# A change to a kernel

A Trainium2 kernel in raw Bass. Each change is traced through the code before it is run; then its result is given, and at the end why.

## The inputs

From the reference program:

~~~python
D_MODEL = 1024
BATCH = 1
SEQ = 1024
DEPTH = 1
HEAD_DIM = 64
BLOCK = 128
WINDOW = 128
A_Q_HEADS = 8
A_KV_HEADS = 2
A_GROUP = A_Q_HEADS // A_KV_HEADS
B_HEADS = 8
N_BRANCHES = 2
ROPE_THETA = 10000.0
RMS_EPS = 1e-6
_ffn_raw = (8 * D_MODEL + 2) // 3
D_FF = ((_ffn_raw + 255) // 256) * 256
A_Q_W = A_Q_HEADS * HEAD_DIM
A_KV_W = A_KV_HEADS * HEAD_DIM
B_W = B_HEADS * HEAD_DIM
GATE_W = N_BRANCHES * D_MODEL
IN_SPLITS = [A_Q_W, A_KV_W, A_KV_W, B_W, B_W, B_W, B_HEADS, GATE_W]
IN_OFFSETS = list(np.cumsum(IN_SPLITS)[:-1])
IN_W = int(sum(IN_SPLITS))
N_ADA = 6
kernel_name = "hybrid_swa_sink_fox_gated_block"
_drawn_inputs = setup_inputs
def setup_inputs(seed: int = 0) -> dict:
    key = jax.random.key(seed)
    ks = jax.random.split(key, 20)
    f32 = jnp.float32
    nrm = lambda k, shape, s: jax.random.normal(k, shape, f32) * s
    x = nrm(ks[0], (BATCH, SEQ, D_MODEL), 1.0)
    c = nrm(ks[1], (BATCH, D_MODEL), 1.0)
    positions = jnp.broadcast_to(jnp.arange(SEQ, dtype=jnp.int32), (BATCH, SEQ))
    w_ada = nrm(ks[2], (DEPTH, D_MODEL, N_ADA * D_MODEL), 0.5 * D_MODEL ** -0.5)
    b_ada = nrm(ks[3], (DEPTH, N_ADA * D_MODEL), 0.01)
    g_pre_mix = 1.0 + nrm(ks[4], (DEPTH, D_MODEL), 0.05)
    g_post_mix = 1.0 + nrm(ks[5], (DEPTH, D_MODEL), 0.05)
    w_in = nrm(ks[6], (DEPTH, D_MODEL, IN_W), D_MODEL ** -0.5)
    b_f = 1.0 + nrm(ks[7], (DEPTH, B_HEADS), 0.1)
    sinks = nrm(ks[8], (DEPTH, A_Q_HEADS), 0.5)
    w_branch_a = nrm(ks[9], (DEPTH, A_Q_W, D_MODEL), A_Q_W ** -0.5)
    w_branch_b = nrm(ks[10], (DEPTH, B_W, D_MODEL), B_W ** -0.5)
    w_out = nrm(ks[11], (DEPTH, D_MODEL, D_MODEL), D_MODEL ** -0.5)
    g_pre_ffn = 1.0 + nrm(ks[12], (DEPTH, D_MODEL), 0.05)
    g_post_ffn = 1.0 + nrm(ks[13], (DEPTH, D_MODEL), 0.05)
    w_ffn_in = nrm(ks[14], (DEPTH, D_MODEL, 2 * D_FF), D_MODEL ** -0.5)
    w_ffn_out = nrm(ks[15], (DEPTH, D_FF, D_MODEL), D_FF ** -0.5)
    return {"x": x, "c": c, "positions": positions, "w_ada": w_ada, "b_ada": b_ada,
            "g_pre_mix": g_pre_mix, "g_post_mix": g_post_mix, "w_in": w_in, "b_f": b_f,
            "sinks": sinks, "w_branch_a": w_branch_a, "w_branch_b": w_branch_b,
            "w_out": w_out, "g_pre_ffn": g_pre_ffn, "g_post_ffn": g_post_ffn,
            "w_ffn_in": w_ffn_in, "w_ffn_out": w_ffn_out}
def setup_inputs(seed=0):
    import zlib
    import numpy as np
    out = dict(_drawn_inputs(seed))
    spreads = {}
    factors = {'b_ada': 3.299, 'b_f': 4.09, 'sinks': 8.0, 'g_post_ffn': 2.702}
    for name, (base, spread) in spreads.items():
        noise = np.random.default_rng([zlib.crc32(name.encode()), seed]).standard_normal(out[name].shape)
        drawn = base * np.exp(spread * noise) if base else spread * noise
        out[name] = __import__('jax').numpy.asarray(drawn.astype(out[name].dtype))
    for name, factor in factors.items():
        out[name] = (out[name] * factor).astype(out[name].dtype)
    return out
~~~

## The kernel

This version passes the check below. Parts that the changes do not touch are left out, as marked.

~~~python
from contextlib import ExitStack
import math
import concourse.bass as bass
from concourse import mybir
F32 = mybir.dt.float32
F32R = mybir.dt.float32r
BF16 = mybir.dt.bfloat16
I32 = mybir.dt.int32
ALU = mybir.AluOpType
ACT = mybir.ActivationFunctionType
P = 128
HALF = 64
NT = 512
EPS = 1e-6
BIG = 3.0e38
MASKED = -1.0e30
ROUND = 1.5 * 2.0 ** 23
TURN = (6.28125, 0.0019350051879882812, 3.019813448190689e-07, 1.0253376273028358e-11)
PI_BELOW = 3.1415925
BR_BANK = (4, 5, 6, 3)
TERMS = ((0, 0), (0, 1), (1, 0))
def hybrid_layer(nc, x, c, positions, w_ada, b_ada, g_pre_mix, g_post_mix, w_in, b_f, sinks,
                 w_branch_a, w_branch_b, w_out, g_pre_ffn, g_post_ffn, w_ffn_in, w_ffn_out,
                 inv_freq, out):
    S, D = x.shape[1], x.shape[2]
    NTOK = S // P
    KD = D // P
    CH = S // NT
    FT = w_ffn_out.shape[1] // P
    DFF = FT * P
    HD = HALF
    A_Q, A_KV, B_H = sinks.shape[1], 2, b_f.shape[1]
    C_QA = 0
    C_KA = C_QA + A_Q * HD
    C_VA = C_KA + A_KV * HD
    C_QB = C_VA + A_KV * HD
    C_KB = C_QB + B_H * HD
    C_VB = C_KB + B_H * HD
    C_F = C_VB + B_H * HD
    C_G = C_F + B_H
    VB_W, VA_W = B_H * HD, A_KV * HD
    WV = VB_W + B_H + VA_W
    SM = 1.0 / math.sqrt(HD)
    assert (S, D, HD, VB_W, A_Q, B_H) == (1024, 1024, 64, 512, 8, 8)
    oT_dram = nc.dram_tensor("oT_dram", (8, P, S), F32, kind="Internal").ap()
    x1_dram = nc.dram_tensor("x1_dram", (NTOK, P, D), F32, kind="Internal").ap()
    ncum_dram = nc.dram_tensor("ncum_dram", (B_H, S), F32, kind="Internal").ap()
    base = (nc.sbuf_base + 63) // 64 * 64
    KB = 1024
    def at(name, off, shape, dt=F32):
        return nc.alloc_sbuf_tensor_at(name, shape, dt, offset=base + off)
    cursor = [0]
    def small(name, shape, dt=F32):
        size = 2 if dt == BF16 else 4
        for n in shape[1:]:
            size *= n
        o = cursor[0]
        cursor[0] += (size + 31) // 32 * 32
        return at(name, o, shape, dt)
# ... lines 60 to 66 left out
    adac = small("adac", [P, 48])
    a_mix = small("a_mix", [P, KD])
    a_ffn = small("a_ffn", [P, KD])
# ... lines 70 to 79 left out
    ssq = small("ssq", [P, 32])
# ... lines 81 to 85 left out
    rms = small("rms", [P, 32])
    rstd = small("rstd", [P, 32])
    P_END = (cursor[0] + 63) // 64 * 64
    H0 = P_END
    W0 = H0 + 64 * KB
    R0 = W0 + 24 * KB
    R_SIZE = nc.sbuf_usable_end - base - R0
    assert R_SIZE >= int(128.5 * KB), R_SIZE
    act_hl = [at(f"act_{s}", H0 + i * 32 * KB, [P, KD, S], F32R) for i, s in enumerate(("hi", "lo"))]
    wraw = at("wraw", W0, [P, 2, KD, P])
    w_hl = [at(f"w_{s}", W0 + (1 + i) * 8 * KB, [P, 2, KD, P], F32R) for i, s in enumerate(("hi", "lo"))]
    CS = 72 * KB + 8 * KD * WV
# ... lines 98 to 126 left out
    adaraw = at("adaraw", R0 + CS - 8 * KB, [P, 2, KD, P])
    ada_acc2 = at("ada_acc2", R0 + CS, [P, 2, P])
    grow = at("grow", R0 + CS, [P, 2, D])
    woraw = at("woraw", R0 + CS + 8 * KB, [P, 2, D])
    xr = at("xr", R0 + 64 * KB, [P, 2, D])
    x1 = at("x1", R0 + 72 * KB, [P, 2, D])
    xn = at("xn", R0 + 80 * KB, [P, 4, D])
    htmp2 = at("htmp2", R0 + 96 * KB, [P, 2, NT])
    junk2 = at("junk2", R0 + 100 * KB, [P, D])
    diag = at("diag", R0 + 96 * KB, [P, 4, P])
    act_ff = at("act_ff", R0, [P, FT, S])
    sl = at("sl", R0 + CS - 8 * KB, [P, 4, NT])
    w2raw = at("w2raw", R0 + 88 * KB, [P, 2, NT])
    w2_hl = [at(f"w2_{s}", R0 + (92 + 4 * i) * KB, [P, 2, NT], F32R) for i, s in enumerate(("hi", "lo"))]
    ah_hl = [at(f"ah_{s}", H0 + 8 * i * KB, [P, 2, S], F32R) for i, s in enumerate(("hi", "lo"))]
    y0 = at("y0", H0 + 16 * KB, [P, NTOK, NT])
    x1r = at("x1r", H0 + 32 * KB, [P, 4, D])
    fin = at("fin", H0 + 48 * KB, [P, 2, D])
    junk3 = at("junk3", H0 + 56 * KB, [P, D])
    PAIRS = 8
    NU = PAIRS * NTOK * 2
    def parts(u):
        return u // 16, (u % 16) // 2, u % 2
    def width(u):
        p, i, _ = parts(u)
        return P * (min(i + 1, 2) if p < 4 else i + 1)
    def first_block(u):
        p, i, _ = parts(u)
        return max(i - 1, 0) if p < 4 else 0
    def scores_slot(u):
        return s_sb[:, u % 3] if u % 3 < 2 else s_sb2[:, :]
    def v_of(u, blk, lo):
        p, _, h = parts(u)
        v = va_hl[:, blk, h] if p < 4 else vb_hl[:, blk, 2 * (p - 4) + h]
        return v[:, 0] if lo else v.rearrange("p a d -> p (a d)")
# ... lines 162 to 176 left out
    chunks = [(0, 0, k_hl, 1, "rope"), (0, 1, k_hl, 1, "rope"), (1, 0, q_hl, 0, "rope"), (1, 1, q_hl, 0, "rope")]
    CUM_STEP = 2
    mm_at = {u: [] for u in range(NU)}
    evac_at = {u: [] for u in range(NU)}
    chunk_bank = [0, 1, 2, 3]
    q_chunk = {0: (2, 3)}
    for p in range(PAIRS - 1):
        if p < 3:
            q_chunk[p + 1] = (len(chunks), len(chunks) + 1)
            for ch in range(CH):
                for s in range(8):
                    mm_at[16 * p + 8 * ch + s].append((len(chunks), 3 * s, 3 * s + 3))
                for part in range(4):
                    evac_at[16 * p + 8 * ch + 8 + part].append((len(chunks), part))
                chunk_bank.append(2 * ((len(chunks) + 1) % 2))
                chunks.append((p + 2, ch, q_hl, (p + 1) % 2, "rope"))
        else:
            q_chunk[p + 1] = (len(chunks) + 2, len(chunks) + 3)
            for j in range(4):
                steps = 4 if p == 3 or j == 0 else 3
                per = 3 * KD // steps
                for s in range(steps):
                    mm_at[16 * p + 4 * j + s].append((len(chunks), per * s, per * s + per))
# ... lines 200 to 202 left out
    N_ROPE = 10
    N_ATT = 13
    N_BR = 3 * KD
    N_FF = N_ATT + N_BR
    N_ADA = 4 * KD
    def h_bank(g):
        return g % 4 if g < 2 * KD else 2 + g % 2
    def y_bank(t):
        return (0, 2, 4, 6, 0, 4, 6, 0)[t]
    with ExitStack() as ctx:
        PS = ctx.enter_context(nc.psum_tensor("PS", [P, 8, NT], F32))
        def sem(name):
            return ctx.enter_context(nc.semaphore(name))
        par_in, bc_in = sem("par_in"), sem("bc_in")
        x_in = [sem("x_in0"), sem("x_in1")]
        ada_in = [sem("ada_in0"), sem("ada_in1")]
        ada2_in = [sem("ada2_in0"), sem("ada2_in1")]
        wv_in = [sem(f"wv_in{k}") for k in range(KD)]
        w_in_s = [sem("w_in_s0"), sem("w_in_s1")]
# ... lines 222 to 226 left out
        xt_ready, h_hi, h_tmp, h_lo = sem("xt_ready"), sem("h_hi"), sem("h_tmp"), sem("h_lo")
        ssq_ok, var_ok, rms_ok, rstd_ok, xn_ok = (sem("ssq_ok"), sem("var_ok"), sem("rms_ok"), sem("rstd_ok"),
                                                  sem("xn_ok"))
# ... lines 230 to 234 left out
        w_hi_ok, w_split = sem("w_hi_ok"), sem("w_split")
# ... lines 236 to 242 left out
        ob_in, ob_hi_ok, ob_split = sem("ob_in"), sem("ob_hi_ok"), sem("ob_split")
        g_ready, g_done = sem("g_ready"), sem("g_done")
        br_ready, br_taken, merged_ok = sem("br_ready"), sem("br_taken"), sem("merged_ok")
        wo_in = [sem("wo_in0"), sem("wo_in1")]
        wo_hi_ok, wo_split, m_hi_ok, m_split = sem("wo_hi_ok"), sem("wo_split"), sem("m_hi_ok"), sem("m_split")
        gcol_ok, diag_ok, grow_ready, grow_ok = sem("gcol_ok"), sem("diag_ok"), sem("grow_ready"), sem("grow_ok")
        xr_in = [sem("xr_in0"), sem("xr_in1")]
        x1_out = [sem("x1_out0"), sem("x1_out1")]
        y_ready, y_sq, y_var, y_rms = sem("y_ready"), sem("y_sq"), sem("y_var"), sem("y_rms")
        y_taken, x1_ok, x1_sq, x1_var, x1_rms, x1_rstd = (sem("y_taken"), sem("x1_ok"), sem("x1_sq"), sem("x1_var"),
                                                          sem("x1_rms"), sem("x1_rstd"))
        ff_ready, silu_ok, ff_ok = sem("ff_ready"), sem("silu_ok"), sem("ff_ok")
        w2_in = [sem("w2_in0"), sem("w2_in1")]
        w2_hi_ok, w2_split = sem("w2_hi_ok"), sem("w2_split")
        ah_hi_ok, ah_split, ah_used = sem("ah_hi_ok"), sem("ah_split"), sem("ah_used")
        z_ready, z_taken, z_sq, z_var, z_rms, fin_ok = (sem("z_ready"), sem("z_taken"), sem("z_sq"), sem("z_var"),
                                                        sem("z_rms"), sem("fin_ok"))
        x1r_in = [sem(f"x1r_in{i}") for i in range(4)]
        done = [sem("done0"), sem("done1")]
        block = ctx.enter_context(nc.Block())
# ... lines 263 to 271 left out
        UNIT = 48
        @block.sync
        def _(sp):
# ... lines 275 to 296 left out
            for n in range(N_ATT):
                if n >= 2:
                    sp.wait_ge(w_split, n - 1)
                if n == 0:
                    sp.dma_start(wraw[:, 0], w_in_v[:, :, C_KA:C_KA + P]).then_inc(w_in_s[0], UNIT)
                elif n < 5:
                    for f, col in enumerate((C_QA + (n - 1) * HD, C_QA + (n + 3) * HD)):
                        sp.dma_start(wraw[:, n % 2, :, f * HD:(f + 1) * HD],
                                     w_in_v[:, :, col:col + HD]).then_inc(w_in_s[n % 2], 16 + 16 * f)
                else:
                    col = (C_KB, C_QB)[(n - 5) % 2] + (n - 5) // 2 * P
                    sp.dma_start(wraw[:, n % 2], w_in_v[:, :, col:col + P]).then_inc(w_in_s[n % 2], UNIT)
                if n > 5 and n % 2 == 0:
                    p = 4 + (n - 5) // 2
                    slot = 1 - p % 2
                    if p == 4:
                        sp.wait_ge(cum_taken, CH)
                        sp.dma_start(ncum_dram, ncum[:, :]).then_inc(cum_out, 16)
                        sp.wait_ge(cum_out, 16)
# ... lines 316 to 322 left out
            with sp.Fori(1, KD // 2 + 1) as it:
                for mm in range(2):
                    col = it * (2 * P) + (mm - 2) * P
                    for j in range(3):
                        n = N_ATT + 3 * mm + j
                        src = w_in_v[:, :, bass.ds(col + (C_G + j * D), P)] if j < 2 else None
                        sp.wait_ge(w_split, it * 6 + (n - 1 - 6))
                        if j < 2:
                            sp.dma_start(wraw[:, n % 2], src)\
                                .then_inc(w_in_s[n % 2], UNIT)
                        else:
                            for f in range(2):
# ... lines 335 to 385 left out
        def _(pool):
            step = [0]
            def link(ins):
                step[0] += 1
                ins.then_inc(pool_step, 1)
                pool.wait_ge(pool_step, step[0])
# ... lines 392 to 411 left out
            def take_wait():
                pool.tensor_tensor(scratch[:, :], ones[:, 0:1], ones[:, 0:1], ALU.mult)
            def split_unit(slot, loads, n, att=False):
                pool.wait_ge(w_in_s[slot], loads)
                if not att:
                    take_wait()
                pool.tensor_copy(w_hl[0][:, slot], wraw[:, slot]).then_inc(w_hi_ok, 1)
                pool.wait_ge(w_hi_ok, n + 1)
                pool.tensor_tensor(w_hl[1][:, slot], wraw[:, slot], w_hl[0][:, slot].bitcast(F32), ALU.subtract)\
                    .then_inc(w_split, 1)
            def split_att(n):
                if n >= 2:
                    pool.wait_ge(proj_ready, 2 * (n - 1))
                split_unit(n % 2, UNIT * (n // 2 + 1), n, att=True)
            def rope_chunk(j):
                n, ch, dst, slot, _ = chunks[j]
                cols = slice(ch * NT, (ch + 1) * NT)
                pool.wait_ge(proj_taken, j + 1)
                pool.tensor_tensor(rope_a[:, :], rope_a[:, :], rope_b[:, :], ALU.add).then_inc(rope_sum, 1)
                pool.wait_ge(rope_sum, j + 1)
                if j >= 4:
                    pool.wait_ge(s_ready, 16 * (n - 2))
                pool.tensor_copy(dst[0][:, slot, cols], rope_a[:, :]).then_inc(rope_hi, 1)
                pool.wait_ge(rope_hi, j + 1)
                pool.tensor_tensor(dst[1][:, slot, cols], rope_a[:, :], dst[0][:, slot, cols].bitcast(F32),
                                   ALU.subtract).then_inc(rope_done, 1)
            split_att(0)
            split_att(1)
# ... lines 440 to 443 left out
            for n in range(7, N_ATT):
                split_att(n)
            pool.wait_ge(proj_ready, len(chunks))
            with pool.Fori(0, KD // 2) as it:
                for mm in range(2):
# ... lines 449 to 451 left out
                            pool.wait_ge(g_ready, it * 8 + (4 * mm + 4))
                        elif r == 1:
                            pool.wait_ge(br_ready, it * 8 + (4 * mm + 4))
                        else:
                            pool.wait_ge(g_ready, it * 8 + (4 * mm + 6))
                        split_unit(n % 2, it * (3 * UNIT) + UNIT * (n // 2 + 1), it * 6 + n)
            for n, last_use in ((N_FF, g_ready), (N_FF + 1, br_ready)):
                pool.wait_ge(last_use, 4 + 4 * KD)
                split_unit(n % 2, UNIT * (n // 2 + 1), n)
            for t in range(NTOK):
                if t >= 4:
                    pool.wait_ge(xt_ready, 3 * KD)
                pool.wait_ge(x1_rstd, t + 1)
                pool.tensor_scalar(xn[:, t % 4], x1[:, t % 2], rstd[:, 16 + t:17 + t], None, ALU.mult).then_inc(xn_ok, 1)
            with pool.Fori(0, FT - 1) as it:
                for j in range(2):
                    n = N_FF + 2 + j
                    pool.wait_ge(ff_ready, it * 4 + (2 * j + 2))
                    split_unit(n % 2, it * UNIT + UNIT * (n // 2 + 1), it * 2 + n)
            for half in range(2):
                with pool.Fori(0, FT // 2) as it:
                    for j in range(2):
                        i0 = FT * half + j
                        pool.wait_ge(w2_in[j], it * 16 + 16 * (FT // 2 * half + 1))
                        pool.wait_ge(ah_used, it * 2 + (i0 + 1))
                        take_wait()
# ... lines 478 to 482 left out
        def _(act):
            def norm_rows(half):
                act.wait_ge(x_in[half], 64)
                for t in range(4 * half, 4 * half + 4):
                    nc.scalar.activation(junk[:, :], xin[:, t], ACT.Square, accum_out=ssq[:, t:t + 1]).then_inc(ssq_ok, 1)
                    act.wait_ge(ssq_ok, t + 1)
                act.wait_ge(var_ok, half + 1)
                nc.scalar.activation(rms[:, 4 * half:4 * half + 4], var[:, 4 * half:4 * half + 4], ACT.Sqrt)\
                    .then_inc(rms_ok, 1)
                act.wait_ge(rstd_ok, half + 1)
                for t in range(4 * half, 4 * half + 4):
                    ins = nc.scalar.activation(xin[:, t], xin[:, t], ACT.Copy, scale=rstd[:, t:t + 1])
                ins.then_inc(xn_ok, 1)
            def h_hi_part(g, scale, shift):
                act.wait_ge(xt_ready, g + 1)
                k, half = g % KD, g // KD % 2
                nc.scalar.activation(act_hl[0][:, k, half * NT:(half + 1) * NT], PS[:, h_bank(g)], ACT.Identity,
                                     bias=shift[:, k:k + 1], scale=scale[:, k:k + 1]).then_inc(h_hi, 1)
            def v_hi_part(t):
                act.wait_ge(v_ready, 2 * t + 1)
                nc.scalar.activation(va_hl[:, t, :, 0, :], PS[:, 7, B_H:B_H + VA_W].rearrange("p (h d) -> p h d", h=A_KV),
                                     ACT.Copy).then_inc(v_hi_ok, 1)
                act.wait_ge(v_ready, 2 * t + 2)
                nc.scalar.activation(vb_hl[:, t, :, 0, :], PS[:, 5 + t % 2, 0:VB_W].rearrange("p (h d) -> p h d", h=B_H),
                                     ACT.Copy).then_inc(v_hi_ok, 1)
# ... lines 508 to 525 left out
            def exps(u):
                w = width(u) + (u < 64)
                act.wait_ge(s_taken, u + 1)
                if u >= 8:
                    act.wait_ge(rden_ok, (u - 8) // 2 + 1)
                probs = scores_slot(u)[:, 0:w]
                nc.scalar.activation(probs, probs, ACT.Exp, bias=nmax[:, u % 8:u % 8 + 1],
                                     scale=-1.0, accum_out=den[:, u % 8:u % 8 + 1]).then_inc(p_ready, 1)
            def group_hi(g, slot, n):
                act.wait_ge(grp_ready, g + 1)
                if slot >= 4:
                    act.wait_ge(pv_done, slot - 3)
                nc.scalar.activation(pt_hl[0][:, slot % 4, 0:n], PS[:, 5 + g % 2, 0:n], ACT.Copy).then_inc(grp_hi, 1)
            def out_tile(tile):
                g = o_group[tile]
                act.wait_ge(grp_ready, g + 1)
                if tile >= 4:
                    act.wait_ge(o_out[tile % 4], 16 * (tile // 4))
                nc.scalar.activation(ostage[:, tile % 4], PS[:, 5 + g % 2, 0:P], ACT.Copy).then_inc(grp_hi, 1)
                return g
            def send_tile(tile):
                act.wait_ge(grp_hi, o_group[tile] + 1)
                p, i = tile // NTOK, tile % NTOK
                act.dma_start(oT_dram[p, :, i * P:(i + 1) * P], ostage[:, tile % 4]).then_inc(o_out[tile % 4], 16)
# ... lines 550 to 573 left out
            def gate(m4, m2, j):
                act.wait_ge(g_ready, m4 + (j + 5))
                act.wait_ge(merged_ok, m2 + (j % 2 + 1))
                nc.scalar.activation(sg[:, j], PS[:, j], ACT.Sigmoid).then_inc(g_done, 1)
            def outputs_hi(p):
                nc.scalar.activation(ob_hl[0][:, p], merged[:, p], ACT.Copy).then_inc(ob_hi_ok, 1)
# ... lines 580 to 586 left out
            def merged_hi(k, half):
                cols = slice(half * NT, (half + 1) * NT)
                nc.scalar.activation(act_hl[0][:, k, cols], merged[:, k, cols], ACT.Copy).then_inc(m_hi_ok, 1)
            act.wait_ge(br_ready, 4 + 4 * KD)
            act.wait_ge(merged_ok, 2 + 2 * KD)
# ... lines 592 to 596 left out
                merged_hi(k, 1)
            for i in range(2):
                for hb in range(2):
                    act.wait_ge(grow_ready, 2 * i + hb + 1)
                    nc.scalar.activation(grow[:, i, hb * NT:(hb + 1) * NT], PS[:, 6 + hb], ACT.Copy).then_inc(grow_ok, 1)
            def y_squares(t):
                b = y_bank(t)
                act.wait_ge(y_ready, t + 1)
                if t > 0:
                    act.wait_ge(x1_sq, t)
                else:
                    act.wait_ge(m_split, 2 * KD)
                nc.scalar.activation(junk2[:, :], PS[:, b:b + 2].rearrange("p a n -> p (a n)"), ACT.Square,
                                     accum_out=ssq[:, 8 + t:9 + t]).then_inc(y_sq, 1)
                act.wait_ge(y_var, t + 1)
                nc.scalar.activation(rms[:, 8 + t:9 + t], var[:, 8 + t:9 + t], ACT.Sqrt).then_inc(y_rms, 1)
            def x1_squares(t):
                act.wait_ge(x1_ok, t + 1)
                nc.scalar.activation(junk2[:, :], x1[:, t % 2], ACT.Square, accum_out=ssq[:, 16 + t:17 + t])\
                    .then_inc(x1_sq, 1)
                act.wait_ge(x1_var, t + 1)
                nc.scalar.activation(rms[:, 16 + t:17 + t], var[:, 16 + t:17 + t], ACT.Sqrt).then_inc(x1_rms, 1)
            for t in range(NTOK):
                y_squares(t)
                x1_squares(t)
                if t in (4, 7):
                    for k in range(KD):
                        h_hi_part(KD * (2 + (t - 4) // 3) + k, a_ffn, adac[:, 3 * KD:4 * KD])
            with act.Fori(0, FT // 2) as it:
                for ff in range(2):
                    for ch in range(CH):
                        act.wait_ge(ff_ready, it * 8 + (4 * ff + ch + 1))
                        act.wait_ge(ff_ok, it * 4 + (2 * ff + ch + 1))
                        nc.scalar.activation(sl[:, 2 * ff + ch], PS[:, 4 * ff + ch], ACT.Silu).then_inc(silu_ok, 1)
            act.wait_ge(ff_ready, 4 * FT)
            act.wait_ge(ff_ok, 4 + 2 * FT)
            for half in range(2):
                with act.Fori(0, FT // 2) as it:
                    for j in range(2):
                        act.wait_ge(ah_used, it * 2 + (FT * half + j + 1))
                        nc.scalar.activation(ah_hl[0][:, j], act_ff[:, bass.ds(it * 2 + j, 1), :]
                                             .rearrange("p a n -> p (a n)"), ACT.Copy).then_inc(ah_hi_ok, 1)
                if half == 0:
# ... lines 640 to 645 left out
            for t in range(NTOK):
                act.wait_ge(z_ready, NTOK + t + 1)
                act.wait_ge(z_sq, NTOK + t)
                nc.scalar.activation(junk3[:, 0:NT], PS[:, t], ACT.Square, accum_out=ssq_b[:, t:t + 1]).then_inc(z_sq, 1)
                act.wait_ge(z_var, t + 1)
                nc.scalar.activation(rms[:, 24 + t:25 + t], var[:, 24 + t:25 + t], ACT.Sqrt).then_inc(z_rms, 1)
        @block.vector
        def _(dve):
            step = [0]
            def link(ins):
                step[0] += 1
                ins.then_inc(dve_step, 1)
                dve.wait_ge(dve_step, step[0])
            nc.vector.memset(credit[:, 0:1], 0.0).then_inc(merged_ok, 2)
            nc.vector.memset(credit[:, 1:2], 0.0).then_inc(ff_ok, 4)
            nc.vector.memset(credit[:, 2:3], 0.0).then_inc(br_taken, 4)
            nc.vector.memset(credit[:, 3:4], 0.0).then_inc(ah_used, 2)
# ... lines 663 to 666 left out
            def norm_rows(half):
                cols = slice(4 * half, 4 * half + 4)
                dve.wait_ge(ssq_ok, 4 * half + 4)
                nc.vector.tensor_scalar(var[:, cols], ssq[:, cols], 1.0 / D, EPS, ALU.mult, ALU.add).then_inc(var_ok, 1)
                dve.wait_ge(rms_ok, half + 1)
                nc.vector.reciprocal(rstd[:, cols], rms[:, cols]).then_inc(rstd_ok, 1)
            dve.wait_ge(bc_in, 64)
            link(nc.vector.tensor_scalar(nsink[:, :], sinkb[:, :], -1.0, None, ALU.mult))
# ... lines 675 to 693 left out
            nc.vector.scalar_tensor_tensor(out=a_mix[:, :], in0=adac[:, KD:2 * KD], scalar=1.0,
                                           in1=pcols[:, 7 * KD:8 * KD], op0=ALU.add, op1=ALU.mult).then_inc(ada_taken, 1)
            dve.wait_ge(ada_taken, 1)
            def h_lo_part(g, scale, shift, tmp):
                k, half = g % KD, g // KD % 2
                dve.wait_ge(h_hi, g + 1)
                nc.vector.tensor_scalar(tmp[:, g % 2], PS[:, h_bank(g)], scale[:, k:k + 1], shift[:, k:k + 1],
                                        ALU.mult, ALU.add).then_inc(h_tmp, 1)
                dve.wait_ge(h_tmp, g + 1)
                cols = slice(half * NT, (half + 1) * NT)
                nc.vector.tensor_tensor(act_hl[1][:, k, cols], tmp[:, g % 2], act_hl[0][:, k, cols].bitcast(F32),
                                        ALU.subtract).then_inc(h_lo, 1)
            def v_lo_part(t):
                dve.wait_ge(v_hi_ok, 2 * t + 1)
                if t == 0:
                    dve.wait_ge(bc_in, 64)
                nc.vector.tensor_tensor(z[:, t], PS[:, 7, 0:B_H], bfb[:, :], ALU.add)
                nc.vector.tensor_tensor(va_hl[:, t, :, 1, :], PS[:, 7, B_H:B_H + VA_W].rearrange("p (h d) -> p h d", h=A_KV),
                                        va_hl[:, t, :, 0, :].bitcast(F32), ALU.subtract).then_inc(v_taken, 1)
                dve.wait_ge(v_hi_ok, 2 * t + 2)
                nc.vector.tensor_tensor(vb_hl[:, t, :, 1, :], PS[:, 5 + t % 2, 0:VB_W].rearrange("p (h d) -> p h d", h=B_H),
                                        vb_hl[:, t, :, 0, :].bitcast(F32), ALU.subtract).then_inc(v_taken, 1)
# ... lines 716 to 776 left out
            def group_lo(g, slot, n):
                dve.wait_ge(grp_hi, g + 1)
                nc.vector.tensor_tensor(pt_hl[1][:, slot % 4, 0:n], PS[:, 5 + g % 2, 0:n],
                                        pt_hl[0][:, slot % 4, 0:n].bitcast(F32), ALU.subtract).then_inc(grp_lo, 1)
# ... lines 781 to 816 left out
            for u in range(NU + 2):
# ... lines 818 to 829 left out
                for j, part in evac_at[u] if u < NU else ():
# ... lines 831 to 834 left out
                    else:
                        dve.wait_ge(proj_hi, j - N_ROPE + 1)
                        nc.vector.tensor_tensor(dst[1][:, slot, cols], PS[:, chunk_bank[j]], dst[0][:, slot, cols].bitcast(F32),
                                                ALU.subtract).then_inc(proj_taken, 1)
            for p in range(8):
                dve.wait_ge(ob_hi_ok, p + 1)
                nc.vector.tensor_tensor(ob_hl[1][:, p], merged[:, p], ob_hl[0][:, p].bitcast(F32), ALU.subtract)\
                    .then_inc(ob_split, 1)
            with dve.Fori(0, KD // 2) as it:
                for mm in range(2):
                    for j in range(4):
# ... lines 846 to 852 left out
                        nc.vector.tensor_reduce(out=ada_acc2[:, a % 2], in_=adaraw[:, a % 2].rearrange("p k n -> p n k"),
                                                op=ALU.add, axis=mybir.AxisListType.X).then_inc(acc_ready, 1)
                    for j in range(4):
                        dve.wait_ge(g_done, it * 8 + (4 * mm + j + 5))
# ... lines 857 to 863 left out
            def merged_lo(k, half):
                cols = slice(half * NT, (half + 1) * NT)
                dve.wait_ge(m_hi_ok, half * KD + k + 1)
                nc.vector.tensor_tensor(act_hl[1][:, k, cols], merged[:, k, cols], act_hl[0][:, k, cols].bitcast(F32),
                                        ALU.subtract).then_inc(m_split, 1)
            dve.wait_ge(merged_ok, 2 + 2 * KD)
            for k in range(KD):
# ... lines 871 to 888 left out
            def residual(t):
                b = y_bank(t)
                dve.wait_ge(y_sq, t + 1)
                nc.vector.tensor_scalar(var[:, 8 + t:9 + t], ssq[:, 8 + t:9 + t], 1.0 / D, EPS, ALU.mult, ALU.add).then_inc(y_var, 1)
                dve.wait_ge(y_rms, t + 1)
                link(nc.vector.reciprocal(rstd[:, 8 + t:9 + t], rms[:, 8 + t:9 + t]))
                if t == 0:
                    dve.wait_ge(grow_ok, 4)
                if t >= 2:
                    dve.wait_ge(x1_out[t % 2], 16 * (t // 2))
                    dve.wait_ge(xn_ok, 2 + t - 1)
                nc.vector.scalar_tensor_tensor(out=x1[:, t % 2], in0=PS[:, b:b + 2].rearrange("p a n -> p (a n)"),
                                               scalar=rstd[:, 8 + t:9 + t], in1=grow[:, 0], op0=ALU.mult,
                                               op1=ALU.mult).then_inc(y_taken, 1)
                dve.wait_ge(y_taken, t + 1)
                dve.wait_ge(xr_in[t % 2], 16 * (t // 2 + 1))
                nc.vector.tensor_tensor(x1[:, t % 2], x1[:, t % 2], xr[:, t % 2], ALU.add).then_inc(x1_ok, 1)
                dve.wait_ge(x1_sq, t + 1)
                nc.vector.tensor_scalar(var[:, 16 + t:17 + t], ssq[:, 16 + t:17 + t], 1.0 / D, EPS, ALU.mult, ALU.add).then_inc(x1_var, 1)
                dve.wait_ge(x1_rms, t + 1)
                nc.vector.reciprocal(rstd[:, 16 + t:17 + t], rms[:, 16 + t:17 + t]).then_inc(x1_rstd, 1)
            for t in range(NTOK):
                residual(t)
                if t in (4, 7):
                    for k in range(KD):
                        h_lo_part(KD * (2 + (t - 4) // 3) + k, a_ffn, adac[:, 3 * KD:4 * KD], htmp2)
            with dve.Fori(0, FT // 2) as it:
                for ff in range(2):
                    for ch in range(CH):
                        dve.wait_ge(silu_ok, it * 4 + (2 * ff + ch + 1))
                        dve.wait_ge(ff_ready, it * 8 + (4 * ff + 2 + ch + 1))
                        nc.vector.tensor_tensor(act_ff[:, bass.ds(it * 2 + ff, 1), ch * NT:(ch + 1) * NT]
                                                .rearrange("p a n -> p (a n)"), PS[:, 4 * ff + 2 + ch], sl[:, 2 * ff + ch],
                                                ALU.mult).then_inc(ff_ok, 1)
            for half in range(2):
                with dve.Fori(0, FT // 2) as it:
                    for j in range(2):
                        dve.wait_ge(ah_hi_ok, it * 2 + (FT * half + j + 1))
                        nc.vector.tensor_tensor(ah_hl[1][:, j], act_ff[:, bass.ds(it * 2 + j, 1), :]
                                                .rearrange("p a n -> p (a n)"), ah_hl[0][:, j].bitcast(F32),
                                                ALU.subtract).then_inc(ah_split, 1)
                if half == 0:
                    for t in range(NTOK):
                        dve.wait_ge(z_ready, t + 1)
                        nc.vector.tensor_copy(y0[:, t], PS[:, t]).then_inc(z_taken, 1)
            for t in range(NTOK):
                dve.wait_ge(z_sq, NTOK + t + 1)
                link(nc.vector.tensor_tensor(ssq[:, 24 + t:25 + t], ssq[:, 24 + t:25 + t], ssq_b[:, t:t + 1], ALU.add))
                nc.vector.tensor_scalar(var[:, 24 + t:25 + t], ssq[:, 24 + t:25 + t], 1.0 / D, EPS, ALU.mult, ALU.add).then_inc(z_var, 1)
                dve.wait_ge(z_rms, t + 1)
                link(nc.vector.reciprocal(rstd[:, 24 + t:25 + t], rms[:, 24 + t:25 + t]))
# ... lines 940 to 946 left out
                link(ins)
                nc.vector.tensor_tensor(fin[:, t % 2], fin[:, t % 2], x1r[:, t % 4], ALU.add).then_inc(fin_ok, 1)
        @block.tensor
        def _(pe):
            def product(out_ap, lhs, rhs, first, last):
                for i, (a, b) in enumerate(TERMS):
                    ins = nc.tensor.matmul(out_ap, lhs[a], rhs[b], start=first and i == 0, stop=last and i == 2)
                return ins
            def transpose_group(g, src):
                k = g % KD
                if 4 <= g < 2 * KD:
                    pe.wait_ge(h_tmp, g - 3)
                elif g >= 2 * KD + 2:
                    pe.wait_ge(h_tmp, g - 1)
                for tt in range(4):
                    ins = nc.tensor.transpose(PS[:, h_bank(g), tt * P:(tt + 1) * P], src[:, tt, k * P:(k + 1) * P], ident[:, :])
                ins.then_inc(xt_ready, 1)
            pe.wait_ge(par_in, 96)
            pe.wait_ge(const_ok, 1)
            nc.tensor.transpose(PS[:, 5, 0:88], prow[:, :], ident[0:88, 0:88]).then_inc(prow_ready, 1)
            pe.wait_ge(xn_ok, 1)
            for g in range(4):
                transpose_group(g, xin[:, 0:4])
# ... lines 970 to 977 left out
            def values(t):
                cols = slice(t * P, (t + 1) * P)
                pe.wait_ge(h_lo, KD * (1 + t // 4))
                if t == 0:
                    pe.wait_ge(wv_split, KD)
# ... lines 983 to 994 left out
            values(0)
            pe.wait_ge(xn_ok, 2)
            for t in range(2):
                for g in range(KD + 4 * t, KD + 4 * t + 4):
                    transpose_group(g, xin[:, 4:8])
                values(t + 1)
            def project(j, first, end):
                n, ch = chunks[j][:2]
                bank = chunk_bank[j]
                if first == 0:
                    pe.wait_ge(w_split, n + 1)
                    if j == 0:
                        pe.wait_ge(h_lo, 2 * KD)
# ... lines 1008 to 1022 left out
            def cumulate(cc):
                if cc == 0:
                    pe.wait_ge(nlf_ok, 1)
                    pe.wait_ge(proj_taken, 1)
                else:
                    pe.wait_ge(cum_taken, cc)
                for tt in range(4):
                    t = 4 * cc + tt
                    dst = PS[0:B_H, 0, tt * P:(tt + 1) * P]
                    nc.tensor.matmul(dst, nlf[:, t], tri[:, :], start=True, stop=False)
                    ins = nc.tensor.matmul(dst, pref[:, t], ones[:, :], start=False, stop=True)
                ins.then_inc(cum_ready, 1)
# ... lines 1035 to 1058 left out
            def free_bank(g):
                if g < 2:
                    pe.wait_ge(v_taken, 2 * NTOK)
                else:
                    kind, n = group_kind[g - 2]
                    pe.wait_ge(*((grp_lo, n + 1) if kind == "p" else (grp_hi, g - 1)))
            def transpose_p(u):
                pe.wait_ge(p_ready, u + 1)
                for g, slot, blocks in p_groups[u]:
                    free_bank(g)
                    for b in blocks:
                        ins = nc.tensor.transpose(PS[:, 5 + g % 2, (b - blocks[0]) * P:(b - blocks[0] + 1) * P],
                                                  scores_slot(u)[:, b * P:(b + 1) * P], ident[:, :])
                    ins.then_inc(grp_ready, 1)
# ... lines 1073 to 1099 left out
            for u in range(NU + 3):
# ... lines 1101 to 1114 left out
                if 1 <= u <= NU:
                    times_v(u - 1)
            pe.wait_ge(proj_taken, len(chunks))
            pe.wait_ge(s_taken, NU)
            pe.wait_ge(o_taken, NU // 2)
            pe.wait_ge(grp_hi, len(group_kind))
            pe.wait_ge(grp_lo, np_groups)
            with pe.Fori(0, KD // 2) as it:
                for mm in range(2):
                    for r in range(3):
                        n = N_ATT + 3 * mm + r
                        pe.wait_ge(w_split, it * 6 + (n + 1))
                        if r < 2:
                            for ch in range(CH):
# ... lines 1129 to 1155 left out
            def out_proj(t, k):
                b = y_bank(t)
                for hb in range(2):
                    ins = product(PS[:, b + hb], [a[:, k, t * P:(t + 1) * P] for a in act_hl],
                                  [w[:, k, hb * NT:(hb + 1) * NT] for w in ob_hl], k == 0, k == KD - 1)
                if k == KD - 1:
                    ins.then_inc(y_ready, 1)
# ... lines 1163 to 1174 left out
                    nc.tensor.matmul(PS[:, 6 + r % 2], ones[:, :], diag[:, :, :].rearrange("p a n -> p (a n)"),
                                     start=True, stop=True).then_inc(grow_ready, 1)
            pe.wait_ge(m_split, 2 * KD)
            for t in range(3, NTOK):
                if t == 3:
                    pe.wait_ge(grow_ok, 4)
                else:
                    pe.wait_ge(y_taken, {4: 1, 5: 3, 6: 4, 7: 5}[t])
                if t == 5:
                    pe.wait_ge(xn_ok, 2 + 4)
                    pe.wait_ge(y_taken, 2)
                for k in range(KD):
                    out_proj(t, k)
                    if t == 5:
                        transpose_group(2 * KD + k, xn)
            pe.wait_ge(xn_ok, 2 + NTOK)
            for k in range(KD):
                transpose_group(3 * KD + k, xn)
            pe.wait_ge(h_lo, 4 * KD)
            pe.wait_ge(y_taken, NTOK)
            with pe.Fori(0, FT // 2) as it:
                for ff in range(2):
                    for j in range(2):
                        n = N_FF + 2 * ff + j
                        pe.wait_ge(w_split, it * 4 + (n + 1))
                        for ch in range(CH):
                            if j == 0 and ch == 0:
                                pe.wait_ge(ff_ok, it * 4 + (2 * ff + 2))
                            for k in range(KD):
                                ins = product(PS[:, 4 * ff + 2 * j + ch], [w[:, n % 2, k] for w in w_hl],
                                              [a[:, k, ch * NT:(ch + 1) * NT] for a in act_hl], k == 0, k == KD - 1)
                            ins.then_inc(ff_ready, 1)
            def down(t, j, first, last):
                return product(PS[:, t], [a[:, j, t * P:(t + 1) * P] for a in ah_hl], [w[:, j] for w in w2_hl], first, last)
            pe.wait_ge(ff_ok, 4 + 2 * FT)
            for half in range(2):
                def operands(it, j):
                    pe.wait_ge(ah_split, it * 2 + (FT * half + j + 1))
                    pe.wait_ge(w2_split, it * 2 + (FT * half + j + 3))
                for j in range(2):
                    operands(0, j)
# ... lines 1216 to 1244 left out
_INS = ["x", "c", "positions", "w_ada", "b_ada", "g_pre_mix", "g_post_mix", "w_in", "b_f", "sinks", "w_branch_a",
        "w_branch_b", "w_out", "g_pre_ffn", "g_post_ffn", "w_ffn_in", "w_ffn_out"]
_OUT = ((1, 1024, 1024), "float32")
def _inverse_frequencies():
    import numpy as np
    half = np.arange(0, 64, 2, dtype=np.float32) / np.float32(64)
    return np.tile(np.float32(1.0) / (np.float32(10000.0) ** half), 4).reshape(128, 1).astype(np.float32)
def kernel(**inputs):
# ... lines 1253 to 1258 left out
    def give(name, a):
        arrays[f"in_{name}_dram"] = a
        args.append(nc.dram_tensor(f"in_{name}_dram", a.shape, mb.dt.from_np(a.dtype), kind="ExternalInput").ap())
# ... lines 1262 to 1264 left out
    args.append(nc.dram_tensor("out_0_dram", _OUT[0], mb.dt.from_np(np.dtype(_OUT[1])), kind="ExternalOutput").ap())
# ... lines 1266 to 1268 left out
~~~

## The check

Each version is built for the chip and then run in the instruction-level simulator with its race detector on. The run must end, and the outputs must be finite and agree with the reference within bounds. A version can fail by a data race, a semaphore race, a deadlock, NaN or inf, wrong values, a read of memory that it has not written, or a refusal by the build. The simulator fills memory that was never written with NaN and refuses most reads of bytes that still belong to an earlier tile.

## Change 1, to the kernel above

~~~diff
--- before.py
+++ after.py
@@ -184,10 +184,11 @@
         if p < 3:
             q_chunk[p + 1] = (len(chunks), len(chunks) + 1)
             for ch in range(CH):
-                for s in range(8):
-                    mm_at[16 * p + 8 * ch + s].append((len(chunks), 3 * s, 3 * s + 3))
+                first, steps = 6 * ch, 6 + 4 * ch
+                for s in range(steps):
+                    mm_at[16 * p + first + s].append((len(chunks), 3 * KD * s // steps, 3 * KD * (s + 1) // steps))
                 for part in range(4):
-                    evac_at[16 * p + 8 * ch + 8 + part].append((len(chunks), part))
+                    evac_at[16 * p + first + steps + part].append((len(chunks), part))
                 chunk_bank.append(2 * ((len(chunks) + 1) % 2))
                 chunks.append((p + 2, ch, q_hl, (p + 1) % 2, "rope"))
         else:
@@ -209,6 +210,11 @@
         return g % 4 if g < 2 * KD else 2 + g % 2
     def y_bank(t):
         return (0, 2, 4, 6, 0, 4, 6, 0)[t]
+    MIX_ORDER = [("residual", 0), ("residual", 1), ("norm", 0), ("residual", 2), ("norm", 1), ("norm", 2),
+                 ("residual", 3), ("norm", 3), ("half", 0)]
+    for t in range(4, NTOK):
+        MIX_ORDER += [("residual", t), ("norm", t)]
+    MIX_ORDER.append(("half", 1))
     with ExitStack() as ctx:
         PS = ctx.enter_context(nc.psum_tensor("PS", [P, 8, NT], F32))
         def sem(name):
@@ -249,8 +255,8 @@
         xr_in = [sem("xr_in0"), sem("xr_in1")]
         x1_out = [sem("x1_out0"), sem("x1_out1")]
         y_ready, y_sq, y_var, y_rms = sem("y_ready"), sem("y_sq"), sem("y_var"), sem("y_rms")
-        y_taken, x1_ok, x1_sq, x1_var, x1_rms, x1_rstd = (sem("y_taken"), sem("x1_ok"), sem("x1_sq"), sem("x1_var"),
-                                                          sem("x1_rms"), sem("x1_rstd"))
+        y_taken, x1_ok, x1_sq, x1_var, x1_rms = (sem("y_taken"), sem("x1_ok"), sem("x1_sq"), sem("x1_var"),
+                                                          sem("x1_rms"))
         ff_ready, silu_ok, ff_ok = sem("ff_ready"), sem("silu_ok"), sem("ff_ok")
         w2_in = [sem("w2_in0"), sem("w2_in1")]
         w2_hi_ok, w2_split = sem("w2_hi_ok"), sem("w2_split")
@@ -458,12 +464,16 @@
             for n, last_use in ((N_FF, g_ready), (N_FF + 1, br_ready)):
                 pool.wait_ge(last_use, 4 + 4 * KD)
                 split_unit(n % 2, UNIT * (n // 2 + 1), n)
-            for t in range(NTOK):
-                if t >= 4:
-                    pool.wait_ge(xt_ready, 3 * KD)
-                pool.wait_ge(x1_rstd, t + 1)
-                pool.tensor_scalar(xn[:, t % 4], x1[:, t % 2], rstd[:, 16 + t:17 + t], None, ALU.mult).then_inc(xn_ok, 1)
-            with pool.Fori(0, FT - 1) as it:
+            for g in range(2 * KD, 4 * KD):
+                k, half = g % KD, g // KD % 2
+                cols = slice(half * NT, (half + 1) * NT)
+                pool.wait_ge(h_tmp, g + 1)
+                pool.tensor_tensor(act_hl[1][:, k, cols], htmp2[:, g % 2], act_hl[0][:, k, cols].bitcast(F32), ALU.subtract)\
+                    .then_inc(h_lo, 1)
+            for j in range(2):
+                pool.wait_ge(ff_ready, 3 + j)
+                split_unit(j, UNIT * ((N_FF + 2 + j) // 2 + 1), N_FF + 2 + j)
+            with pool.Fori(1, FT - 1) as it:
                 for j in range(2):
                     n = N_FF + 2 + j
                     pool.wait_ge(ff_ready, it * 4 + (2 * j + 2))
@@ -616,18 +626,26 @@
                     .then_inc(x1_sq, 1)
                 act.wait_ge(x1_var, t + 1)
                 nc.scalar.activation(rms[:, 16 + t:17 + t], var[:, 16 + t:17 + t], ACT.Sqrt).then_inc(x1_rms, 1)
-            for t in range(NTOK):
-                y_squares(t)
-                x1_squares(t)
-                if t in (4, 7):
+            for kind, t in MIX_ORDER:
+                if kind == "residual":
+                    y_squares(t)
+                elif kind == "norm":
+                    x1_squares(t)
+                else:
                     for k in range(KD):
-                        h_hi_part(KD * (2 + (t - 4) // 3) + k, a_ffn, adac[:, 3 * KD:4 * KD])
-            with act.Fori(0, FT // 2) as it:
+                        h_hi_part(KD * (2 + t) + k, a_ffn, adac[:, 3 * KD:4 * KD])
+            def silu(ff, ch):
+                nc.scalar.activation(sl[:, 2 * ff + ch], PS[:, 4 * (1 - ff) + ch], ACT.Silu).then_inc(silu_ok, 1)
+            for ff in range(2):
+                for ch in range(CH):
+                    act.wait_ge(ff_ready, (1, 3, 5, 6)[2 * ff + ch])
+                    silu(ff, ch)
+            with act.Fori(1, FT // 2) as it:
                 for ff in range(2):
                     for ch in range(CH):
                         act.wait_ge(ff_ready, it * 8 + (4 * ff + ch + 1))
                         act.wait_ge(ff_ok, it * 4 + (2 * ff + ch + 1))
-                        nc.scalar.activation(sl[:, 2 * ff + ch], PS[:, 4 * ff + ch], ACT.Silu).then_inc(silu_ok, 1)
+                        silu(ff, ch)
             act.wait_ge(ff_ready, 4 * FT)
             act.wait_ge(ff_ok, 4 + 2 * FT)
             for half in range(2):
@@ -903,23 +921,43 @@
                 dve.wait_ge(y_taken, t + 1)
                 dve.wait_ge(xr_in[t % 2], 16 * (t // 2 + 1))
                 nc.vector.tensor_tensor(x1[:, t % 2], x1[:, t % 2], xr[:, t % 2], ALU.add).then_inc(x1_ok, 1)
+            def x1_norm(t):
                 dve.wait_ge(x1_sq, t + 1)
                 nc.vector.tensor_scalar(var[:, 16 + t:17 + t], ssq[:, 16 + t:17 + t], 1.0 / D, EPS, ALU.mult, ALU.add).then_inc(x1_var, 1)
                 dve.wait_ge(x1_rms, t + 1)
-                nc.vector.reciprocal(rstd[:, 16 + t:17 + t], rms[:, 16 + t:17 + t]).then_inc(x1_rstd, 1)
-            for t in range(NTOK):
-                residual(t)
-                if t in (4, 7):
+                link(nc.vector.reciprocal(rstd[:, 16 + t:17 + t], rms[:, 16 + t:17 + t]))
+                if t >= 4:
+                    dve.wait_ge(xt_ready, 3 * KD)
+                nc.vector.tensor_scalar(xn[:, t % 4], x1[:, t % 2], rstd[:, 16 + t:17 + t], None, ALU.mult).then_inc(xn_ok, 1)
+            def h_tmp_part(g):
+                k = g % KD
+                dve.wait_ge(h_hi, g + 1)
+                if g >= 2 * KD + 2:
+                    dve.wait_ge(h_lo, g - 1)
+                nc.vector.tensor_scalar(htmp2[:, g % 2], PS[:, h_bank(g)], a_ffn[:, k:k + 1], adac[:, 3 * KD + k:3 * KD + k + 1],
+                                        ALU.mult, ALU.add).then_inc(h_tmp, 1)
+            for kind, t in MIX_ORDER:
+                if kind == "residual":
+                    residual(t)
+                elif kind == "norm":
+                    x1_norm(t)
+                else:
                     for k in range(KD):
-                        h_lo_part(KD * (2 + (t - 4) // 3) + k, a_ffn, adac[:, 3 * KD:4 * KD], htmp2)
-            with dve.Fori(0, FT // 2) as it:
+                        h_tmp_part(KD * (2 + t) + k)
+            for ff in range(2):
+                for ch in range(CH):
+                    dve.wait_ge(silu_ok, 2 * ff + ch + 1)
+                    dve.wait_ge(ff_ready, (2, 4, 7, 8)[2 * ff + ch])
+                    nc.vector.tensor_tensor(act_ff[:, ff, ch * NT:(ch + 1) * NT], PS[:, 4 * (1 - ff) + 2 + ch],
+                                            sl[:, 2 * ff + ch], ALU.mult).then_inc(ff_ok, 1)
+            with dve.Fori(1, FT // 2) as it:
                 for ff in range(2):
                     for ch in range(CH):
                         dve.wait_ge(silu_ok, it * 4 + (2 * ff + ch + 1))
                         dve.wait_ge(ff_ready, it * 8 + (4 * ff + 2 + ch + 1))
                         nc.vector.tensor_tensor(act_ff[:, bass.ds(it * 2 + ff, 1), ch * NT:(ch + 1) * NT]
-                                                .rearrange("p a n -> p (a n)"), PS[:, 4 * ff + 2 + ch], sl[:, 2 * ff + ch],
-                                                ALU.mult).then_inc(ff_ok, 1)
+                                                .rearrange("p a n -> p (a n)"), PS[:, 4 * (1 - ff) + 2 + ch],
+                                                sl[:, 2 * ff + ch], ALU.mult).then_inc(ff_ok, 1)
             for half in range(2):
                 with dve.Fori(0, FT // 2) as it:
                     for j in range(2):
@@ -1181,18 +1219,44 @@
                 else:
                     pe.wait_ge(y_taken, {4: 1, 5: 3, 6: 4, 7: 5}[t])
                 if t == 5:
-                    pe.wait_ge(xn_ok, 2 + 4)
                     pe.wait_ge(y_taken, 2)
                 for k in range(KD):
                     out_proj(t, k)
-                    if t == 5:
-                        transpose_group(2 * KD + k, xn)
-            pe.wait_ge(xn_ok, 2 + NTOK)
-            for k in range(KD):
+                    for kk in {(4, 6): (0,), (4, 7): (1,)}.get((t, k), (k + 2,) if t == 5 and k + 2 < KD else ()):
+                        if kk == 0:
+                            pe.wait_ge(xn_ok, 2 + 4)
+                            pe.wait_ge(y_taken, 2)
+                        transpose_group(2 * KD + kk, xn)
+            def ff_bank(ff, j, ch):
+                return 4 * (1 - ff) + 2 * j + ch
+            def up(ff, j, ch, n, k):
+                return product(PS[:, ff_bank(ff, j, ch)], [w[:, n % 2, k] for w in w_hl],
+                               [a[:, k, ch * NT:(ch + 1) * NT] for a in act_hl], k == 0, k == KD - 1)
+            pe.wait_ge(h_lo, 3 * KD)
+            pe.wait_ge(y_taken, NTOK - 1)
+            for j in range(2):
+                pe.wait_ge(w_split, N_FF + j + 1)
+                for k in range(KD):
+                    ins = up(0, j, 0, N_FF + j, k)
+                    if j == 1 and k >= 5:
+                        pe.wait_ge(xn_ok, 2 + NTOK)
+                        transpose_group(3 * KD + k - 5, xn)
+                ins.then_inc(ff_ready, 1)
+            for k in range(3, KD):
                 transpose_group(3 * KD + k, xn)
-            pe.wait_ge(h_lo, 4 * KD)
+            for j in range(2):
+                for k in range(KD):
+                    pe.wait_ge(h_lo, 3 * KD + k + 1)
+                    ins = up(0, j, 1, N_FF + j, k)
+                ins.then_inc(ff_ready, 1)
             pe.wait_ge(y_taken, NTOK)
-            with pe.Fori(0, FT // 2) as it:
+            for j in range(2):
+                pe.wait_ge(w_split, N_FF + 2 + j + 1)
+                for ch in range(CH):
+                    for k in range(KD):
+                        ins = up(1, j, ch, N_FF + 2 + j, k)
+                    ins.then_inc(ff_ready, 1)
+            with pe.Fori(1, FT // 2) as it:
                 for ff in range(2):
                     for j in range(2):
                         n = N_FF + 2 * ff + j
@@ -1201,8 +1265,7 @@
                             if j == 0 and ch == 0:
                                 pe.wait_ge(ff_ok, it * 4 + (2 * ff + 2))
                             for k in range(KD):
-                                ins = product(PS[:, 4 * ff + 2 * j + ch], [w[:, n % 2, k] for w in w_hl],
-                                              [a[:, k, ch * NT:(ch + 1) * NT] for a in act_hl], k == 0, k == KD - 1)
+                                ins = up(ff, j, ch, n, k)
                             ins.then_inc(ff_ready, 1)
             def down(t, j, first, last):
                 return product(PS[:, t], [a[:, j, t * P:(t + 1) * P] for a in ah_hl], [w[:, j] for w in w2_hl], first, last)
~~~

### Trace

1. The diff, in order.
   - Query chunks, pairs 0..2: `mm_at`/`evac_at` go from 8+8 steps to 6 and 10. Banks 0 and 2.
   - New list `MIX_ORDER` of residual, norm and half entries.
   - Semaphore `x1_rstd` is removed.
   - Pool: the `xn` loop is removed. Pool now writes `act_hl[1]` for groups 16..31 (`h_tmp`, `h_lo`), and the first two splits are peeled.
   - ACT: the tail loop follows `MIX_ORDER`. `silu` reads bank `4 * (1 - ff) + ch`, with trip 0 peeled.
   - DVE: `residual` is cut in two, with `x1_norm` now writing `xn`. `h_tmp_part` writes `htmp2`. Trip 0 of the product is peeled.
   - PE: transposes of groups 16..31 are spread through t=4, t=5 and the first up products. Trip 0 is peeled.

2. Chunk schedule. For ch=0, `first, steps` = 0, 6, so step s covers 4s..4s+4, with products at u=16p+0..5 and evacuation at 16p+6..9. For ch=1 it is 6, 10: `24*s//10` gives 0,2,4,7,9,12,14,16,19,21,24, which is contiguous and ends at 24. Products fall at 16p+6..15 and evacuation at 16p+16..19. Does a bank get rewritten before it is drained? Chunk 4 (bank 2) is drained by u=9, and chunk 6 (bank 2) starts at u=16. Chunk 5 (bank 0) is drained at 16..19, and chunk 7 (bank 0) starts at 22. The last evacuation for p=2 is still at 48..51. The spacing holds; the waits in `project` and `rope_products` are partly left out.

3. Pool rope writes. `pool.wait_ge(s_ready, 16 * (n - 2))` for n=p+2 asks for 16p scores before the other query slot is overwritten. At u=16p+6 those scores precede the evacuation in the schedule, so moving chunk ch=0 two units earlier does not ask for a later score.

4. `x1_rstd` removal. Its increment was on the reciprocal in `residual` and its wait was in the removed Pool loop. Both are gone. The new `link(...)` on the reciprocal orders DVE's own read of `rstd` in the following `tensor_scalar`. That is needed, since the Trainium skill's VectorE page says a same-engine read-after-write without a semaphore can be stale. Closed.

5. The order of the tail on each engine. `MIX_ORDER` begins r0, r1, n0, r2, n1, n2, r3, n3, half 0, then r4, n4, and so on to r7, n7, half 1. On DVE, `residual(2)` waits `xn_ok` for 2+2-1=3: two from the first norm plus n0, which precedes it. `residual(3)` waits 4, and n1 precedes it. `residual(4)` waits 5, and n2 precedes it. DVE's own order is consistent for `x1[:, t % 2]`.

6. The same list on ACT. `residual` maps to `y_squares(t)` and `norm` to `x1_squares(t)`. The body of `y_squares` lies outside every hunk and still reads `if t > 0: act.wait_ge(x1_sq, t)`. Does the list satisfy that wait by hand?
   - Entry r0: `y_squares(0)` waits `y_ready` 1 and `m_split` 16, increments `y_sq` to 1, waits `y_var` 1, and does the square root.
   - Entry r1: `y_squares(1)` waits `y_ready` 2, then `x1_sq` >= 1.
   - Entry n0: `x1_squares(0)` is the first instruction with `.then_inc(x1_sq, 1)`. It stands behind r1 on the same ACT stream.

   In the old loop, `y_squares(t); x1_squares(t)` put `x1_squares(0)` before `y_squares(1)`, so the wait was already met. Now ACT stands at a wait that only a later ACT instruction raises.

7. Could something else raise `x1_sq`? The printed increments are only the one in `x1_squares`. Some credit lines after `ah_used` are left out. A starting credit on `x1_sq` would let `dve.wait_ge(x1_sq, t + 1)` in the original pass before `ssq[:, 16 + t:17 + t]` was written, leaving DVE's read of it unordered in a version that passes. So no such credit is consistent with the passing kernel. The hunk positions also fit an unchanged `y_squares`: the offset is +10 after the Pool hunk, and the ACT hunk starts at 616→626 with `x1_squares` context.

8. The rest of the machine at that point. DVE completes `residual(0)` through `x1_ok` = 1. In `residual(1)` it waits `y_sq` 2, which `y_squares(1)` never issues. PE runs t=3, then t=4 after `y_taken` 1, and stops at k=6 on `pe.wait_ge(xn_ok, 2 + 4)`, with `xn_ok` at 2. Pool stops at `h_tmp` 17 after its splits. Every engine's missing increment traces back to ACT's wait.

9. Bank check for the transposes, in case the tail did proceed. `h_bank(16..31)` is 2 or 3. `y_bank(1)` = 2 occupies 2 and 3 and is released by `y_taken` 2, which is waited for before group 16. Tiles 4..7 use 0,1 / 4,5 / 6,7 / 0,1, never 2 or 3. Group 18 on waits `h_tmp` g-1, so DVE has read the slot's earlier group. Closed.

10. Pool as the writer of `act_hl[1]`. Its operands are `htmp2` and `act_hl`, both SBUF, so the bar on PSUM in the Trainium skill's GPSIMD page does not touch them. `h_tmp` g+1 is raised by DVE after `h_hi` g+1, so both inputs exist. `h_tmp_part` waits `h_lo` g-1 before reusing `htmp2[:, g % 2]`, that is, group g-2 is done. Closed.

11. Peeled FFN trip. Banks for ff=0 are 4,5 (j=0) and 6,7 (j=1); for ff=1 they are 0..3. PE's order of `ff_ready` is (0,0,0), (0,1,0), (0,0,1), (0,1,1), then ff=1 as 5..8. ACT waits 1,3,5,6 and DVE 2,4,7,8, which match. Tile 7's banks 0,1 are released by `y_taken` NTOK before ff=1. Tile 6's banks 6,7 and tile 5's 4,5 are released by NTOK-1 before ff=0. Pool's peeled splits wait 3 and 4: `ff_ready` 3 means the j=0 weights are finished and 4 the j=1 weights. The counts agree.

12. Weighing. Most new counts close: chunk ranges, `xn` ownership, transpose banks and peeled counts. One does not: `y_squares(1)` waits for `x1_sq` 1 ahead of the only instruction on its own stream that provides it. This does not depend on timing, and no race was found ahead of it on the printed lines. The forecast is that ACT stops there for ever, with DVE, PE and Pool following.

Verdict before the run: it deadlocks (chance of passing: 3 in 100).

### Result

The version deadlocked.

~~~text
DeadlockException: Deadlock detected!
simulate(): machine quiescent with 26 timeline(s) still parked — deadlock:
  core 0 I-2380: parked on SemWait { wait: SyncWait { sync_type: semaphore, id: 204, ant_name: Some("x1_sq"), wait_mode: sem_ge_imm, wait_value: Some(1), wait_reg: None }, receive_overhead_ns: 8 }
  core 0 I-387: parked on SemWait { wait: SyncWait { sync_type: semaphore, id: 203, ant_name: Some("x1_ok"), wait_mode: sem_ge_imm, wait_value: Some(2), wait_reg: None }, receive_overhead_ns: 0 }
  core 0 I-4607: parked on SemWait { wait: SyncWait { sync_type: semaphore, id: 199, ant_name: Some("y_sq"), wait_mode: sem_ge_imm, wait_value: Some(2), wait_reg: None }, receive_overhead_ns: 7 }
  core 0 I-789: parked on SemWait { wait: SyncWait { sync_type: semaphore, id: 129, ant_name: Some("h_tmp"), wait_mode: sem_ge_imm, wait_value: Some(17), wait_reg: None }, receive_overhead_ns: 35 }
[cut]
~~~

## Trying a fix

Step 6: I-2380 is parked on `x1_sq` 1; I-387, I-4607 and I-789 lack `x1_ok` 2, `y_sq` 2 and `h_tmp` 17. `y_squares` must wait one tile less. Separately, `split_unit(j, ...)` gives unit N_FF + 2 = 39 slot 0; its slot is 39 % 2 = 1.

~~~diff
--- before.py
+++ after.py
@@ -473,5 +473,5 @@
             for j in range(2):
                 pool.wait_ge(ff_ready, 3 + j)
-                split_unit(j, UNIT * ((N_FF + 2 + j) // 2 + 1), N_FF + 2 + j)
+                split_unit((N_FF + 2 + j) % 2, UNIT * ((N_FF + 2 + j) // 2 + 1), N_FF + 2 + j)
             with pool.Fori(1, FT - 1) as it:
                 for j in range(2):
@@ -613,7 +613,7 @@
                 b = y_bank(t)
                 act.wait_ge(y_ready, t + 1)
-                if t > 0:
-                    act.wait_ge(x1_sq, t)
-                else:
+                if t > 1:
+                    act.wait_ge(x1_sq, t - 1)
+                elif t == 0:
                     act.wait_ge(m_split, 2 * KD)
                 nc.scalar.activation(junk2[:, :], PS[:, b:b + 2].rearrange("p a n -> p (a n)"), ACT.Square,
~~~

Entries r2 and r3 now ask for `x1_sq` 1 and 2, which n0 and n1 supply earlier on ACT. `junk2` stays ordered: each square is followed by ACT's wait on `y_var` or `x1_var`, which DVE raises after that square. Units 39 and 40 then use slots 1 and 0, freed by `ff_ready` 3 and 4. The risk is a race on a left-out line, such as sync's tail loads or the banks of the query chunks; a pass is likelier. Chance of passing: 85 in 100.

The patched version passed the check.

The run confirms the patched version as a whole (not run on a chip). The patch cures both faults and gives up no part of the change. "must wait one tile less" is too strong: the new `x1_sq` t - 1 wait adds no order, since `x1_squares(t - 2)` already waited for `x1_var` t - 1, so dropping the wait would also do. The slot repair was not tested alone, and its fault never showed in a run.

## Why change 1 failed

A stream cannot pass a wait whose only increment lies later on it; the rule comes from the code. In the passing kernel the loop `y_squares(t)`, `x1_squares(t)` put the increment before the wait. The Trainium skill's page on hangs names unsatisfiable semaphore waits as a cause, so a chip would hang too (not run).

For the slot, the rule is that a peeled trip keeps its units' own slots: PE reads `w[:, n % 2, k]`, and the old loop passed `n % 2`.

The trace in hindsight. The forecast before the first run was right, and step 6 decided it. Step 7 argued around left-out credit lines; the result shows `x1_sq` had not reached 1.

Step 11 is false where it says "The counts agree". The peeled splits are units 39 and 40, but `split_unit(j, ...)` uses slots 0 and 1. For unit 39 it waits `w_in_s[0]` for 20 units, the count due from unit 38, and `ff_ready` 3 leaves unit 38's weights in slot 0 still in use until 4. Step 12's "One does not" is therefore also false: two do not. The patched version takes the slot from the unit number, so it lacks this second fault, which the failing run never reached.

To carry over. When a change reorders calls on one engine's stream, recheck every wait inside the unchanged helpers against the new positions of the increments that it counts. When a loop trip is peeled, recompute the slot index from the unit number.
